# A change to a kernel

A Trainium2 kernel in raw Bass. Each change is traced through the code before it is run; then its result is given, and at the end why.

## The inputs

From the reference program:

~~~python
D_MODEL = 2048
BATCH = 1
SEQ = 256
DEPTH = 2
HEAD_DIM = 128
D_MIX = D_MODEL
A_VDIM = 2 * HEAD_DIM
A_HEADS = (D_MIX // 2) // A_VDIM
B_HEADS = (D_MIX // 4) // HEAD_DIM
C_HEADS = (D_MIX // 4) // HEAD_DIM
IDX_HEADS = 16
IDX_DIM = 128
D_FF = 4 * D_MODEL
N_BUCKETS = 32
MAX_DISTANCE = 128
N_BIAS_HEADS = A_HEADS + C_HEADS
TOPK_CAP = 256
Q_BLOCK = 128
ALPHA = (2 * DEPTH) ** 0.25
INIT_BETA = (8 * DEPTH) ** -0.25
LN_EPS = 1e-5
RMS_EPS = 1e-5
NEG_INF = -1e30
SPLIT_SIZES = [
    A_HEADS * 2 * HEAD_DIM,
    A_HEADS * 2 * HEAD_DIM,
    A_HEADS * A_VDIM,
    B_HEADS * HEAD_DIM,
    B_HEADS * HEAD_DIM,
    B_HEADS * HEAD_DIM,
    C_HEADS * HEAD_DIM,
    C_HEADS * HEAD_DIM,
    C_HEADS * HEAD_DIM,
    IDX_HEADS * IDX_DIM,
    IDX_DIM,
    IDX_HEADS,
]
N_IN = sum(SPLIT_SIZES)
SPLIT_POINTS = [int(v) for v in np.cumsum(SPLIT_SIZES)[:-1]]
kernel_name = 'hybrid_diff_stickbreak_dsa_deepnorm'
_drawn_inputs = setup_inputs
def setup_inputs(seed: int = 0) -> dict:
    key = jax.random.key(seed)
    ks = jax.random.split(key, 16)
    f32 = jnp.float32
    x = jax.random.normal(ks[0], (BATCH, SEQ, D_MODEL), f32)
    w_in = jax.random.normal(ks[1], (DEPTH, D_MODEL, N_IN), f32) * D_MODEL ** -0.5
    w_out = jax.random.normal(ks[2], (DEPTH, D_MIX, D_MODEL), f32) * (D_MIX ** -0.5 * INIT_BETA)
    lam_vecs = jax.random.normal(ks[3], (DEPTH, 4, HEAD_DIM), f32) * 0.1
    a_norm_g = 1.0 + 0.02 * jax.random.normal(ks[4], (DEPTH, A_VDIM), f32)
    b_norm_g = 1.0 + 0.02 * jax.random.normal(ks[5], (DEPTH, B_HEADS * HEAD_DIM), f32)
    c_norm_g = 1.0 + 0.02 * jax.random.normal(ks[6], (DEPTH, C_HEADS * HEAD_DIM), f32)
    idx_k_norm_g = 1.0 + 0.02 * jax.random.normal(ks[7], (DEPTH, IDX_DIM), f32)
    idx_k_norm_b = 0.02 * jax.random.normal(ks[8], (DEPTH, IDX_DIM), f32)
    ln1_g = 1.0 + 0.02 * jax.random.normal(ks[9], (DEPTH, D_MODEL), f32)
    ln1_b = 0.02 * jax.random.normal(ks[10], (DEPTH, D_MODEL), f32)
    w_up = jax.random.normal(ks[11], (DEPTH, D_MODEL, D_FF), f32) * D_MODEL ** -0.5
    w_down = jax.random.normal(ks[12], (DEPTH, D_FF, D_MODEL), f32) * (D_FF ** -0.5 * INIT_BETA)
    ln2_g = 1.0 + 0.02 * jax.random.normal(ks[13], (DEPTH, D_MODEL), f32)
    ln2_b = 0.02 * jax.random.normal(ks[14], (DEPTH, D_MODEL), f32)
    rel_bias = 0.2 * jax.random.normal(ks[15], (N_BUCKETS, N_BIAS_HEADS), f32)
    return {'x': x, 'w_in': w_in, 'w_out': w_out, 'lam_vecs': lam_vecs,
            'a_norm_g': a_norm_g, 'b_norm_g': b_norm_g, 'c_norm_g': c_norm_g,
            'idx_k_norm_g': idx_k_norm_g, 'idx_k_norm_b': idx_k_norm_b,
            'ln1_g': ln1_g, 'ln1_b': ln1_b, 'w_up': w_up, 'w_down': w_down,
            'ln2_g': ln2_g, 'ln2_b': ln2_b, 'rel_bias': rel_bias}
def setup_inputs(seed=0):
    import zlib
    import numpy as np
    out = dict(_drawn_inputs(seed))
    spreads = {}
    factors = {'a_norm_g': 7.092, 'b_norm_g': 7.67, 'c_norm_g': 6.163, 'idx_k_norm_b': 2.836}
    for name, (base, spread) in spreads.items():
        noise = np.random.default_rng([zlib.crc32(name.encode()), seed]).standard_normal(out[name].shape)
        drawn = base * np.exp(spread * noise) if base else spread * noise
        out[name] = __import__('jax').numpy.asarray(drawn.astype(out[name].dtype))
    for name, factor in factors.items():
        out[name] = (out[name] * factor).astype(out[name].dtype)
    return out
~~~

## The kernel

This version passes the check below. Parts that the changes do not touch are left out, as marked.

~~~python
import math
from contextlib import ExitStack
import concourse.bass as bass
import numpy as np
from concourse import mybir
F32 = mybir.dt.float32
F32R = mybir.dt.float32r
ALU = mybir.AluOpType
ACT = mybir.ActivationFunctionType
AX_X = mybir.AxisListType.X
P = 128
LN_EPS = 1e-5
RMS_EPS = 1e-5
NEG_INF = -1e30
TAKEN = -3e38
N_BUCKETS = 32
MAX_DISTANCE = 128
IDX_HEADS = 16
TOPK_CAP = 256
COLS = 512
PAIR = 2
RING = 4
WARM = 9
WARM_FIRST = 4
AHEAD = 2
def bucket_of(dist):
    half = N_BUCKETS // 2
    if dist < half:
        return max(dist, 0)
    f = np.float32
    large = half + int(f(np.log(f(dist) / f(half))) / f(math.log(MAX_DISTANCE / half)) * f(N_BUCKETS - half))
    return min(large, N_BUCKETS - 1)
def build(nc, x, w_in, w_out, lam_vecs, a_norm_g, b_norm_g, c_norm_g, idx_k_norm_g, idx_k_norm_b,
          ln1_g, ln1_b, w_up, w_down, ln2_g, ln2_b, rel_bias, out):
    _, SEQ, D = x.shape
    DEPTH, _, N_IN = w_in.shape
    D_FF = w_up.shape[2]
    HD = lam_vecs.shape[2]
    N_BIAS = rel_bias.shape[1]
    A_HEADS = D // 2 // (2 * HD)
    TOP_K = min(TOPK_CAP, SEQ // 4)
    SCALE = HD ** -0.5
    IDX_SCALE = IDX_HEADS ** -0.5 * HD ** -0.5
    ALPHA = (2 * DEPTH) ** 0.25
    LAM_INIT = [0.8 - 0.6 * math.exp(-0.3 * layer) for layer in range(DEPTH)]
    KT = D // P
    UNITS = KT // PAIR
    TT = SEQ // P
    HC = COLS // P
    LOAD = 4
    LOADS = KT // LOAD
# ... lines 52 to 54 left out
    A_Q, A_K, A_V, B_Q, B_K, B_V, C_Q, C_K, C_V, I_Q, I_K, I_W, END = at_
    assert END == N_IN
    KW = END - I_K
    IDX_CHUNKS = IDX_HEADS // HC
    KINDS = ["C", "A", "A", "B"]
    G = len(KINDS)
    MIX_ROWS = [3 * D // 4 // P, 0, D // 4 // P, D // 2 // P]
    PROJ = [("token", C_V, COLS), ("token", I_K, KW)] + [("feature", I_Q + i * COLS, COLS) for i in range(IDX_CHUNKS)]
    IKW, IDX0 = 1, 2
    QCH, KCH, VCH = [], [], []
# ... lines 65 to 71 left out
    SOFT = [KCH[g] + 1 for g in range(G)]
    N_PROJ = len(PROJ)
    N_OUT = D // COLS
    OUT0 = N_PROJ
    MLP0 = OUT0 + N_OUT
    QUARTERS = D_FF // D
    UPS = D // COLS
    Q_CHUNKS = UPS + N_OUT
    NC = MLP0 + QUARTERS * Q_CHUNKS
    LAST_OUT, LAST_DOWN = MLP0 - 1, NC - 1
    ALL_KEYS = TOP_K
    FROM = [ALL_KEYS if IDX0 <= c % NC < IDX0 + IDX_CHUNKS else 0 for c in range(DEPTH * NC)]
    DOWN_LAST0 = NC - N_OUT
    ALL = DEPTH * NC
    KIND, WIDTH = [], []
    for layer in range(DEPTH):
# ... lines 88 to 91 left out
    CLOSING = [c % NC in (LAST_OUT, LAST_DOWN) for c in range(ALL)]
    OPENING = [c > 0 and c % NC in (0, MLP0) for c in range(ALL)]
    BANKS, USES, used = [], [], [0] * HC
# ... lines 95 to 102 left out
    FEATS = [sum(k == "feature" for k in KIND[:c]) for c in range(ALL)]
    UPS_BEFORE = [sum(KIND[d] == "feature" and d % NC >= MLP0 for d in range(c)) for c in range(ALL)]
    HID_L = QUARTERS * KT - (HC - TT)
    N_SOFT = (G - 1) * TT
    PIECES = [(0, PAIR)] + [(PAIR, HC)] + [(HC * j, HC * (j + 1)) for j in range(1, LOADS)]
    TURN_AT = [None, None, 0, 2, 4]
    FIRST_SPLITS = [(0,), (1, 2), (3, 4), (5, 6), (7,)]
    def x_count(e, t, j):
        return TT * len(PIECES) + 2 * LOADS * (e - 1) + LOADS * t + j + 1
    def first_count(p, t):
        return TT * p + t + 1
    def norm_count(n, t, j):
        return 2 * LOADS * n + LOADS * t + j + 1
    def hidden_count(layer, quarter, k):
        n = k + 1 if quarter > 0 else TT if k < HC else TT + k - HC + 1
        return layer * HID_L + (quarter * KT - (HC - TT) if quarter > 0 else 0) + n
    with ExitStack() as ctx:
        def sb(name, shape, dt=F32):
            return ctx.enter_context(nc.sbuf_tensor(name, shape, dt))
        def sem(name):
            return ctx.enter_context(nc.semaphore(name))
# ... lines 124 to 127 left out
        act_b = sb("act_b", [P, KT, 2, SEQ], F32R)
        y = sb("y", [P, TT, D])
        q_t = sb("q_t", [P, HC, SEQ])
# ... lines 131 to 137 left out
        k_idx_t = sb("k_idx_t", [P, SEQ])
# ... lines 139 to 157 left out
        nmr = sb("nmr", [P, TT])
        park = sb("park", [P, 2 * PAIR, COLS], F32R)
        b_col = sb("b_col", [P, (2 * DEPTH - 1) * KT])
        sumsq = sb("sumsq", [P, 4])
        neg_max = sb("neg_max", [P, TT, HC])
        denom = sb("denom", [P, TT, HC])
        r_den = sb("r_den", [P, TT, HC])
        pw = ctx.enter_context(nc.psum_tensor("pw", [P, HC, COLS], F32))
        pa = ctx.enter_context(nc.psum_tensor("pa", [P, HC, COLS], F32))
        skew = nc.dram_tensor("skew", [P * N_BIAS, 3 * P], F32, kind="Internal").ap()
# ... lines 168 to 170 left out
        S0 = work[:, 0:512].rearrange("p (h k) -> p h k", h=HC)
        S1 = work[:, 512:1536].rearrange("p (h k) -> p h k", h=HC)
        rows = work[:, 0:1024].rearrange("p (t n) -> p t n", t=TT)
        mid = work[:, 1536:3072]
        junk = work[:, 3072:4096]
        top = work[:, 3072:4608]
        pd0 = work[:, 2304:2560].rearrange("p (h k) -> p h k", h=2)
        pd1 = work[:, 2560:3072].rearrange("p (h k) -> p h k", h=2)
        ln_g, ln_b = work[:, 0:D], work[:, D:2 * D]
        lam_in = work[:, 4096:4096 + 4 * HD]
        lam_pairs = lam_in.rearrange("p (m two d) -> p m two d", two=2, d=HD)
        lam_products = work[:, 3072:3072 + 2 * HD].rearrange("p (m d) -> p m d", d=HD)
        b_rows = half[0:(2 * DEPTH - 1) * KT, 0, 0:P]
        hidden = k_t
        hidden_rows = v_r
        vec = work[:, 0:3072].rearrange("p (h j) -> p h j", h=N_BIAS)
        x_landed = [sem(f"x_landed{p}") for p in range(len(PIECES))]
        first_k_landed = sem("first_k_landed")
        first_k_hi = sem("first_k_hi")
        first_k_lo = sem("first_k_lo")
        landed = [sem(f"landed{s}") for s in range(LOADS)]
        first_landed = [sem(f"first_landed{u}") for u in range(UNITS)]
        hi_ready = sem("hi_ready")
        lo_ready = sem("lo_ready")
        unit_free = sem("unit_free")
        bank_full = [sem(f"bank_full{b}") for b in range(HC)]
        bank_free = [sem(f"bank_free{b}") for b in range(HC)]
        half_copied = sem("half_copied")
        b_landed = sem("b_landed")
# ... lines 200 to 206 left out
        mix_hi = sem("mix_hi")
        mix_ready = sem("mix_ready")
        rows_relu = sem("rows_relu")
        ht_ps = sem("ht_ps")
        hid_ready = sem("hid_ready")
        b_hi = sem("b_hi")
        b_ready = sem("b_ready")
        kidx_var = sem("kidx_var")
        kidx_seed = sem("kidx_seed")
        kidx_ready = sem("kidx_ready")
        kidx_ps = sem("kidx_ps")
        kidx_sb = sem("kidx_sb")
        idx_ps = sem("idx_ps")
        idx_relu = sem("idx_relu")
        idx_added = sem("idx_added")
        scores_ps = sem("scores_ps")
        logits_ready = sem("logits_ready")
        exp_done = sem("exp_done")
        diff_ready = sem("diff_ready")
        pt_ps = sem("pt_ps")
        pt_sb = sem("pt_sb")
        z_ps = sem("z_ps")
        z_abs = sem("z_abs")
        log1p_done = sem("log1p_done")
        keep_ready = sem("keep_ready")
# ... lines 232 to 258 left out
        N_CONSTS = 4
        class Steps:
            def __init__(self, eng, semaphore):
                self.eng, self.sem, self.n = eng, semaphore, 0
            def did(self, ins):
                ins.then_inc(self.sem, 1)
                self.n += 1
            def wait(self):
                self.eng.wait_ge(self.sem, self.n)
        OPEN_HOME = [("park", 0, None), ("act_b", 0, 1), ("act_b", 1, 3), ("ring", 0, 4), ("ring", 1, 5), ("act_b", 2, 5),
                     ("ring", 2, 6), ("ring", 3, 7)]
        OPEN_IN_SLOT = [u for u, (where, _, _) in enumerate(OPEN_HOME) if where == "ring"]
# ... lines 271 to 283 left out
        def unit_hi(c, u):
            return unit_home(c, u, 0)
        def unit_lo(c, u):
            return unit_home(c, u, 1)
        def before_unit(c, u):
            if CLOSING[c] and u < RING:
                return c - N_OUT, UNITS - 1
            if CLOSING[c]:
                return c - 1, u
            if OPENING[c]:
                v = OPEN_HOME[u][2]
                return (c - 1, v) if v is not None else (-1, 0)
            if u >= RING:
                return c, u - RING
            return c - 1, OPEN_IN_SLOT[u] if c > 0 and OPENING[c - 1] else u + RING
# ... lines 299 to 306 left out
            def load(c, s, src):
                if c > 0:
                    sp.wait_ge(lo_ready, (c - 1) * UNITS + LOAD // PAIR * (s + 1))
                nc.sync.dma_start(raw[:, LOAD * s:LOAD * (s + 1), 0:WIDTH[c]], src).then_inc(landed[s], 16)
            def load_offsets():
                for layer in range(DEPTH):
                    for i, src in enumerate((ln1_b, ln2_b)):
                        n = 2 * layer + i
                        if n < 2 * DEPTH - 1:
                            nc.sync.dma_start(half[n * KT:(n + 1) * KT, 0, 0:P],
                                              src[layer:layer + 1, :].rearrange("l (k p) -> (l k) p", p=P)).then_inc(b_landed, 16)
            def load_gains(layer):
                if layer > 0:
                    sp.wait_ge(rows_ready, TT * G * layer)
                for dst, src in ((g_a, a_norm_g), (g_b, b_norm_g), (g_c, c_norm_g), (g_ik, idx_k_norm_g), (b_ik, idx_k_norm_b)):
                    nc.sync.dma_start(dst, src[layer:layer + 1, :].broadcast_to([P, src.shape[1]])).then_inc(gains_landed, 16)
                nc.sync.dma_start(lam_in, lam_vecs.rearrange("l m d -> l (m d)")[layer:layer + 1, :].broadcast_to([P, 4 * HD])) \
                    .then_inc(lam_landed, 16)
            _, col0, width0 = PROJ[0]
            def load_x(p):
                cols = slice(PIECES[p][0] * P, PIECES[p][1] * P)
                nc.sync.dma_start(y[:, :, cols], x_v[:, :, cols]).then_inc(x_landed[p], 16)
# ... lines 329 to 369 left out
            def mask(dst, cols, compare, base, mult, step_, fill, init):
                nonlocal n_step
                nc.gpsimd.memset(dst, init).then_inc(pool_step, 1)
                n_step += 1
                pool.wait_ge(pool_step, n_step)
                return nc.gpsimd.affine_select(out=dst, in_=dst, compare_op=compare, fill=fill, base=base,
                                               pattern=[[step_, cols]], channel_multiplier=mult)
# ... lines 377 to 403 left out
            def load_ln(layer, g, b):
                for dst, src in ((ln_g, g), (ln_b, b)):
                    nc.gpsimd.dma_start(dst, src[layer:layer + 1, :].broadcast_to([P, D])).then_inc(ln_landed, 16)
# ... lines 407 to 418 left out
        def _(pe):
            def wait_bank(c, b):
                if USES[c][b] > 0:
                    pe.wait_ge(bank_free[b], USES[c][b])
            def feature_unit(c, u):
                hi, lo = unit_hi(c, u), unit_lo(c, u)
# ... lines 425 to 442 left out
            def token_k(c, u, t, src, i):
                hi, lo, width, b = unit_hi(c, u), unit_lo(c, u), WIDTH[c], BANKS[c][t]
                k = PAIR * u + i
                x_hi, x_lo = src[:, k, 0, t * P:(t + 1) * P], src[:, k, 1, t * P:(t + 1) * P]
                nc.tensor.matmul(pw[:, b, 0:width], x_hi, hi[:, i, :], start=(k == 0), stop=False)
                nc.tensor.matmul(pw[:, b, 0:width], x_hi, lo[:, i, :], start=False, stop=False)
                return nc.tensor.matmul(pw[:, b, 0:width], x_lo, hi[:, i, :], start=False, stop=(k == KT - 1))
            def token_tile(c, u, t, src):
                b = BANKS[c][t]
                if u == 0:
                    wait_bank(c, b)
                for i in range(PAIR):
                    last = token_k(c, u, t, src, i)
                if u == UNITS - 1:
                    last.then_inc(bank_full[b], 1)
                elif t == TT - 1:
                    last.then_inc(unit_free, 1)
# ... lines 460 to 475 left out
            def token_unit(c, u, src):
                pe.wait_ge(lo_ready, c * UNITS + u + 1)
                for t in range(TT):
                    token_tile(c, u, t, src)
            def turn_first(p, t):
                pe.wait_ge(x_landed[p], 16)
                n = TT * p + t
                if n >= HC:
                    pe.wait_ge(a_ready, n - HC + 1)
                k0, k1 = PIECES[p]
                for k in range(k0, k1):
                    last = nc.tensor.transpose(pa[:, n % HC, (k - k0) * P:(k - k0 + 1) * P], y[:, t, k * P:(k + 1) * P], ident[:])
                last.then_inc(xt_ps, 1)
            def turn_x(e, t, j):
                pe.wait_ge(gained, norm_count(e - 1, t, j))
                if t > 0:
                    pe.wait_ge(a_ready, x_count(e, t - 1, j))
                for i in range(HC):
                    last = nc.tensor.transpose(pa[:, j, i * P:(i + 1) * P],
                                               y[:, t, (HC * j + i) * P:(HC * j + i + 1) * P], ident[:])
                last.then_inc(xt_ps, 1)
            def turn_hidden(layer, t):
                pe.wait_ge(rows_relu, TT * layer + t + 1)
                for i in range(HC):
                    last = nc.tensor.transpose(pa[:, t, i * P:(i + 1) * P], hidden_rows[:, t, i * P:(i + 1) * P], ident[:])
                last.then_inc(ht_ps, 1)
            def taken(c):
                b = BANKS[c][-1]
                pe.wait_ge(bank_free[b], USES[c][b] + 1)
            def turn_offsets():
                pe.wait_ge(b_landed, 16 * (2 * DEPTH - 1))
                n = (2 * DEPTH - 1) * KT
                nc.tensor.transpose(pa[:, 3, SEQ:SEQ + n], b_rows, ident[0:n, 0:n]).then_inc(b_turned, 1)
            def turn_k_idx(layer):
                pe.wait_ge(kidx_ready, layer + 1)
                for t in range(TT):
                    last = nc.tensor.transpose(pa[:, 3, t * P:(t + 1) * P], ikw[:, t, 0:HD], ident[:])
                last.then_inc(kidx_ps, 1)
            def row_products(keys, done):
                for h in range(HC):
                    last = nc.tensor.matmul(pa[:, 0, h * P:(h + 1) * P], q_t[:, h, 0:P], keys(h)[:, 0:P], start=True, stop=True)
                last.then_inc(done, 1)
                for h in range(HC):
                    last = nc.tensor.matmul(pa[:, 1 + h // 2, h % 2 * SEQ:(h % 2 + 1) * SEQ], q_t[:, h, P:SEQ], keys(h),
                                            start=True, stop=True)
                last.then_inc(done, 1)
            def index_logits(layer, i):
                taken(layer * NC + IDX0 + i)
                if i == 0:
                    pe.wait_ge(kidx_sb, layer + 1)
                else:
                    pe.wait_ge(idx_relu, TT * IDX_CHUNKS * layer + TT * i)
                row_products(lambda h: k_idx_t[:], idx_ps)
            def scores(layer, g):
                taken(layer * NC + KCH[g])
                if g == 0:
                    pe.wait_ge(idx_relu, TT * IDX_CHUNKS * (layer + 1))
                else:
                    pe.wait_ge(mix_ready, TT * (G * layer + g))
                if KINDS[g] != "B":
                    row_products(lambda h: k_t[:, h, :], scores_ps)
                    return
                for h in range(HC):
                    nc.tensor.matmul(pa[:, h // 2, h % 2 * SEQ:(h % 2 + 1) * SEQ], k_t[:, h, 0:P], q_t[:, h, :],
                                     start=True, stop=True)
                for h in range(HC):
                    last = nc.tensor.matmul(pa[:, 2, h * P:(h + 1) * P], k_t[:, h, P:SEQ], q_t[:, h, P:SEQ],
                                            start=True, stop=True)
                last.then_inc(z_ps, 1)
            def log_after(layer):
                pe.wait_ge(keep_ready, layer + 1)
                keep1 = top[:, 1024:1536].rearrange("p (h t) -> p h t", h=HC)
                for b in range(2):
                    nc.tensor.matmul(pa[:, b, :], later[:], top[:, b * COLS:(b + 1) * COLS], start=True, stop=False)
                    nc.tensor.matmul(pa[:, b, :].rearrange("p (h t) -> p h t", h=2)[:, :, P:SEQ], ones[:],
                                     keep1[:, 2 * b:2 * b + 2, :], start=False, stop=True)
                nc.tensor.matmul(pa[:, 2, :], later[:], top[:, 1024:1536], start=True, stop=True).then_inc(after_ps, 1)
            def turn_probs(layer, g):
                heads = HC if KINDS[g] == "C" else 2
# ... lines 555 to 587 left out
            def turn_rows(layer, g):
                for t in range(TT):
                    pe.wait_ge(rows_ready, TT * (G * layer + g) + t + 1)
                    for i in range(HC):
                        last = nc.tensor.transpose(pa[:, 2 + t, i * P:(i + 1) * P], rows[:, t, i * P:(i + 1) * P], ident[:])
                    last.then_inc(ot_ps, 1)
            def close_block(c, e):
                for t in range(TT):
                    for u in range(UNITS):
                        if t == 0:
                            pe.wait_ge(lo_ready, c * UNITS + u + 1)
                        token_tile(c, u, t, act_b)
                        if t > 0 and e < 2 * DEPTH and u >= UNITS - 3:
                            turn_x(e, 0, u - (UNITS - 3))
# ... lines 602 to 687 left out
            def warm(n):
                for _ in range(n):
                    nc.tensor.matmul(pw[:, HC - 1, 0:P], ones[:], ones[:], start=True, stop=True)
# ... lines 691 to 701 left out
        def _(act):
            steps = Steps(act, act_step)
            nc.scalar.preload_act_table_set("natural_log_exp_and_others")
            def split_hi(c, u):
# ... lines 706 to 713 left out
                elif before >= 0:
                    b = BANKS[before][-1]
                    act.wait_ge(bank_full[b], USES[before][b] + 1)
                i = 0
                if c == 0 and u == 0:
# ... lines 719 to 722 left out
            def copy_halves(c):
                for n, b in enumerate(BANKS[c]):
                    act.wait_ge(bank_full[b], USES[c][b] + 1)
                    n_tok = SEQ - FROM[c]
                    nc.scalar.activation(half[:, n, FROM[c]:SEQ], pw[:, b, n_tok:2 * n_tok], ACT.Copy).then_inc(half_copied, 1)
            def hidden_hi(c):
                k0 = HC * ((c % NC - MLP0) % Q_CHUNKS)
                for n in range(HC):
                    act.wait_ge(hid_ready, HC * UPS_BEFORE[c] + n + 1)
                    nc.scalar.activation(act_b[:, k0 + n, 0, :], hidden[:, n, :], ACT.Copy).then_inc(b_hi, 1)
            def turned_hidden_hi(layer, t):
                act.wait_ge(ht_ps, TT * layer + t + 1)
                nc.scalar.activation(act_b[:, 0:HC, 0, t * P:(t + 1) * P], pa[:, t, :].rearrange("p (i t) -> p i t", i=HC),
                                     ACT.Copy).then_inc(b_hi, 1)
            def take_first(p, t):
                act.wait_ge(xt_ps, first_count(p, t))
                k0, k1 = PIECES[p]
                nc.scalar.activation(act_a[:, k0:k1, 0, t * P:(t + 1) * P],
                                     pa[:, (TT * p + t) % HC, 0:(k1 - k0) * P].rearrange("p (i t) -> p i t", i=k1 - k0),
                                     ACT.Copy).then_inc(a_hi, 1)
            def first_chunk():
                act.wait_ge(first_k_landed, 16)
                nc.scalar.activation(unit_hi(0, 0)[:, 0:1, :], raw[:, 0:1, 0:WIDTH[0]], ACT.Copy).then_inc(first_k_hi, 1)
                for p, units in enumerate(FIRST_SPLITS):
                    for t in range(TT):
                        take_first(p, t)
                    for u in units:
                        split_hi(0, u)
            def take_x(e, t, j):
                act.wait_ge(xt_ps, x_count(e, t, j))
                for i in range(HC):
                    k = HC * j + i
                    last = nc.scalar.activation(act_a[:, k, 0, t * P:(t + 1) * P], pa[:, j, i * P:(i + 1) * P], ACT.Identity,
                                                bias=b_col[:, (e - 1) * KT + k:(e - 1) * KT + k + 1])
                last.then_inc(a_hi, 1)
            def power(dst, ln, src, scale):
                steps.did(nc.scalar.activation(ln, src, ACT.Ln, bias=eps[:], scale=scale))
                steps.wait()
                return nc.scalar.activation(dst, ln, ACT.Exp, scale=-0.5)
            def index_relu(layer, i):
                for t in range(TT):
                    n = TT * (IDX_CHUNKS * layer + i) + t + 1
                    act.wait_ge(idx_ps, n)
                    if i > 0:
                        act.wait_ge(idx_added, n - TT)
                    lo, hi = (0, 1) if t == 0 else (1, 3)
                    nc.scalar.activation(s_all[:, lo * COLS:hi * COLS], pa[:, lo:hi, :].rearrange("p b n -> p (b n)"), ACT.Relu) \
                        .then_inc(idx_relu, 1)
            def exps(layer, g, t):
                act.wait_ge(logits_ready, N_SOFT * layer + TT * g + t + 1)
                s = (S0, S1)[t]
                for h in range(HC):
                    last = nc.scalar.activation(s[:, h, :], s[:, h, :], ACT.Exp, bias=neg_max[:, t, h:h + 1],
                                                accum_out=denom[:, t, h:h + 1])
                last.then_inc(exp_done, 1)
            def copy_probs(layer, g):
                heads = HC if KINDS[g] == "C" else 2
                for t in range(TT):
                    act.wait_ge(pt_ps, N_SOFT * layer + TT * g + t + 1)
                    n = heads * P * (t + 1)
                    o = heads * P * t
                    nc.scalar.activation(mid[:, o:o + n], pa[:, t:HC, :].rearrange("p b n -> p (b n)")[:, 0:n], ACT.Copy) \
                        .then_inc(pt_sb, 1)
            def stick_abs(layer):
                act.wait_ge(z_ps, layer + 1)
                nc.scalar.activation(mid, pa[:, 0:3, :].rearrange("p b n -> p (b n)"), ACT.Abs, scale=SCALE).then_inc(z_abs, 1)
            def stick_log1p(layer):
                act.wait_ge(z_abs, layer + 1)
                steps.did(nc.scalar.activation(mid, mid, ACT.Exp, scale=-1.0))
                steps.wait()
                nc.scalar.activation(mid, mid, ACT.Ln, bias=1.0).then_inc(log1p_done, 1)
            def stick_exp(layer):
                act.wait_ge(log_a, layer + 1)
                nc.scalar.activation(mid, mid, ACT.Exp).then_inc(a_exp, 1)
# ... lines 797 to 812 left out
            def take_rows(layer, g):
                for t in range(TT):
                    act.wait_ge(ot_ps, TT * (G * layer + g) + t + 1)
                    nc.scalar.activation(act_b[:, HC * g:HC * (g + 1), 0, t * P:(t + 1) * P],
                                         pa[:, 2 + t, :].rearrange("p (i t) -> p i t", i=HC), ACT.Copy).then_inc(mix_hi, 1)
            def norm_seed(n, t):
                act.wait_ge(var_ready, TT * n + t + 1)
                power(seed[:, t:t + 1], seed_ln[:, t:t + 1], mv[:, t, 1:2], 1.0).then_inc(ln_seed, 1)
            def centre(n, t, j):
                act.wait_ge(rstd_ready, TT * n + t + 1)
                piece = y[:, t, j * COLS:(j + 1) * COLS]
                nc.scalar.activation(piece, piece, ACT.Identity, bias=nmr[:, t:t + 1], scale=rstd[:, t:t + 1]) \
                    .then_inc(centred, 1)
# ... lines 826 to 859 left out
            def mixer(layer):
                for lc in range(MLP0):
# ... lines 862 to 871 left out
                    for u in range(UNITS):
                        split_hi(c, u)
                        if u == AHEAD - 1 and lc > 0 and KIND[c - 1] == "feature":
                            copy_halves(c - 1)
                        if (lc, u) == (IKW + 1, 4):
                            act.wait_ge(kidx_var, layer + 1)
                            power(seed[:, 0:TT], seed_ln[:, 0:TT], mv[:, :, 1], 1.0).then_inc(kidx_seed, 1)
                        if (lc, u) == (IDX0 + 1, 0):
                            act.wait_ge(kidx_ps, layer + 1)
                            if layer == 0:
                                act.wait_ge(b_turned, 1)
                                nc.scalar.activation(b_col[:], pa[:, 3, SEQ:SEQ + (2 * DEPTH - 1) * KT], ACT.Copy) \
                                    .then_inc(b_col_ready, 1)
                            nc.scalar.activation(k_idx_t[:], pa[:, 3, 0:SEQ], ACT.Copy).then_inc(kidx_sb, 1)
                        if (lc, u) == (IDX0 + 1, 1):
                            act.wait_ge(lam_sum, layer + 1)
                            nc.scalar.activation(lam[:], lam[:], ACT.Exp).then_inc(lam_exp, 1)
                        if IDX0 < lc <= IDX0 + IDX_CHUNKS and u == 5:
                            if c == IDX0 + 1:
                                act.wait_ge(bias_ready, 1)
                            index_relu(layer, lc - 1 - IDX0)
                        for g in range(G):
                            v = SOFT[g]
                            if (lc, u) == (v + 1, 4) and KINDS[g] != "B":
                                copy_probs(layer, g)
                            if (lc, u) == (v + 1, 1) and KINDS[g] == "B":
                                stick_exp(layer)
                            if (lc, u) == (v + 1, 6):
                                square_sums(layer, g)
                            if (lc, u) == (v + 2, 0):
# ... lines 902 to 934 left out
        def _(dve):
            steps = Steps(dve, dve_step)
            V = nc.vector
            def did(ins):
                steps.did(ins)
            def split_lo(c, u):
                i = 0
                if c == 0 and u == 0:
                    i = 1
                dve.wait_ge(hi_ready, c * UNITS + u + 1)
                V.tensor_tensor(unit_lo(c, u)[:, i:PAIR, :], raw[:, PAIR * u + i:PAIR * (u + 1), 0:WIDTH[c]],
                                unit_hi(c, u)[:, i:PAIR, :].bitcast(F32), ALU.subtract).then_inc(lo_ready, 1)
            def full(c, b):
                dve.wait_ge(bank_full[b], USES[c][b] + 1)
            def add_halves(c, dst):
                for n, b in enumerate(BANKS[c]):
                    dve.wait_ge(half_copied, HC * FEATS[c] + n + 1)
                    V.tensor_tensor(dst[:, n, FROM[c]:SEQ], pw[:, b, 0:SEQ - FROM[c]], half[:, n, FROM[c]:SEQ], ALU.add) \
                        .then_inc(bank_free[b], 1)
            def take_values(c, t):
                b = BANKS[c][t]
                full(c, b)
                V.tensor_copy(v_r[:, t, :], pw[:, b, :]).then_inc(bank_free[b], 1)
            def take_hidden(c):
                k0 = HC * ((c % NC - MLP0) % Q_CHUNKS)
                layer, quarter = c // NC, (c % NC - MLP0) // Q_CHUNKS
                for n, b in enumerate(BANKS[c]):
                    dve.wait_ge(half_copied, HC * FEATS[c] + n + 1)
                    V.tensor_tensor(hidden[:, n, :], pw[:, b, 0:SEQ], half[:, n, :], ALU.add).then_inc(bank_free[b], 1)
                    dve.wait_ge(bank_free[b], USES[c][b] + 1)
                    V.scalar_tensor_tensor(out=hidden[:, n, :], in0=hidden[:, n, :], scalar=0.0, in1=hidden[:, n, :],
                                           op0=ALU.max, op1=ALU.mult).then_inc(hid_ready, 1)
# ... lines 967 to 971 left out
            def take_hidden_rows(c, t):
                b = BANKS[c][t]
                full(c, b)
                did(V.tensor_scalar(hidden_rows[:, t, :], pw[:, b, :], 0.0, None, ALU.max))
                steps.wait()
                V.tensor_tensor(hidden_rows[:, t, :], hidden_rows[:, t, :], pw[:, b, :], ALU.mult).then_inc(bank_free[b], 1)
                dve.wait_ge(bank_free[b], USES[c][b] + 1)
                dve.sem_inc(rows_relu, 1)
            def turned_hidden_lo(layer, t):
                dve.wait_ge(b_hi, HID_L * layer + t + 1)
                V.tensor_tensor(act_b[:, 0:HC, 1, t * P:(t + 1) * P], pa[:, t, :].rearrange("p (i t) -> p i t", i=HC),
                                act_b[:, 0:HC, 0, t * P:(t + 1) * P].bitcast(F32), ALU.subtract).then_inc(b_ready, 1)
            def add_to_y(c, n, t, with_stats):
                first = c % NC < MLP0 + Q_CHUNKS
# ... lines 986 to 988 left out
                if first:
                    if c >= MLP0:
                        dve.wait_ge(offset_done, TT * LOADS * (c // NC * 2 + (c % NC >= MLP0)))
                    V.scalar_tensor_tensor(out=piece, in0=piece, scalar=ALPHA, in1=pw[:, b, :], op0=ALU.mult, op1=ALU.add) \
                        .then_inc(bank_free[b], 1)
                else:
                    V.tensor_tensor(piece, piece, pw[:, b, :], ALU.add).then_inc(bank_free[b], 1)
                if with_stats:
                    dve.wait_ge(bank_free[b], USES[c][b] + 1)
                    did(V.bn_stats(stats[:, t, n, :], piece))
            def take_first_lo(p, t):
                dve.wait_ge(a_hi, first_count(p, t))
                k0, k1 = PIECES[p]
                V.tensor_tensor(act_a[:, k0:k1, 1, t * P:(t + 1) * P],
                                pa[:, (TT * p + t) % HC, 0:(k1 - k0) * P].rearrange("p (i t) -> p i t", i=k1 - k0),
                                act_a[:, k0:k1, 0, t * P:(t + 1) * P].bitcast(F32), ALU.subtract).then_inc(a_ready, 1)
            def first_chunk():
                dve.wait_ge(first_k_hi, 1)
                V.tensor_tensor(unit_lo(0, 0)[:, 0:1, :], raw[:, 0:1, 0:WIDTH[0]],
                                unit_hi(0, 0)[:, 0:1, :].bitcast(F32), ALU.subtract).then_inc(first_k_lo, 1)
                for p, units in enumerate(FIRST_SPLITS):
                    for t in range(TT):
                        take_first_lo(p, t)
                    for u in units:
                        split_lo(0, u)
            def take_x_lo(e, t, j):
                dve.wait_ge(a_hi, x_count(e, t, j))
                for i in range(HC):
                    k = HC * j + i
                    last = V.scalar_tensor_tensor(out=act_a[:, k, 1, t * P:(t + 1) * P], in0=pa[:, j, i * P:(i + 1) * P],
                                                  scalar=b_col[:, (e - 1) * KT + k:(e - 1) * KT + k + 1],
                                                  in1=act_a[:, k, 0, t * P:(t + 1) * P].bitcast(F32),
                                                  op0=ALU.add, op1=ALU.subtract)
                last.then_inc(a_ready, 1)
            def residual_offset(n, i):
                t, j = divmod(i, LOADS)
                cols = slice(j * COLS, (j + 1) * COLS)
                dve.wait_ge(gained, norm_count(n, t, j))
                V.tensor_tensor(y[:, t, cols], y[:, t, cols], ln_b[:, cols], ALU.add).then_inc(offset_done, 1)
            def refine(lo, hi, src, scale, eps_value):
                did(V.tensor_scalar(var[:, lo:hi], src, scale, eps_value, ALU.mult, ALU.add))
                did(V.tensor_tensor(step[:, lo:hi], seed[:, lo:hi], seed[:, lo:hi], ALU.mult))
                steps.wait()
                did(V.tensor_tensor(step[:, lo:hi], step[:, lo:hi], var[:, lo:hi], ALU.mult))
                steps.wait()
                did(V.tensor_scalar(step[:, lo:hi], step[:, lo:hi], -0.5, 1.5, ALU.mult, ALU.add))
                steps.wait()
                did(V.tensor_tensor(rstd[:, lo:hi], step[:, lo:hi], seed[:, lo:hi], ALU.mult))
                steps.wait()
            def aggregate(t):
                steps.wait()
                V.bn_aggr(mv[:, t, :], stats[:, t, :, :].rearrange("p a b -> p (a b)")).then_inc(var_ready, 1)
            def scales(n, t):
                dve.wait_ge(ln_seed, TT * n + t + 1)
                refine(t, t + 1, mv[:, t, 1:2], 1.0, LN_EPS)
                V.scalar_tensor_tensor(out=nmr[:, t:t + 1], in0=mv[:, t, 0:1], scalar=-1.0, in1=rstd[:, t:t + 1],
                                       op0=ALU.mult, op1=ALU.mult).then_inc(rstd_ready, 1)
            def gain(n, t, j):
                cols = slice(j * COLS, (j + 1) * COLS)
                dve.wait_ge(ln_landed, 32 * (n + 1))
                dve.wait_ge(centred, norm_count(n, t, j))
                V.tensor_tensor(y[:, t, cols], y[:, t, cols], ln_g[:, cols], ALU.mult).then_inc(gained, 1)
            def last_gain(n, t, j):
                cols = slice(j * COLS, (j + 1) * COLS)
                dve.wait_ge(var_ready, TT * n + t + 1)
                V.scalar_tensor_tensor(out=y[:, t, cols], in0=y[:, t, cols], scalar=mv[:, t, 0:1], in1=ln_g[:, cols],
                                       op0=ALU.subtract, op1=ALU.mult).then_inc(gained, 1)
            def last_offset(n, t, j):
                cols = slice(j * COLS, (j + 1) * COLS)
                dve.wait_ge(gained, norm_count(n, t, j))
                V.scalar_tensor_tensor(out=y[:, t, cols], in0=y[:, t, cols], scalar=rstd[:, t:t + 1], in1=ln_b[:, cols],
                                       op0=ALU.mult, op1=ALU.add).then_inc(out_ready[t][j], 1)
            def lambda_sums(layer):
                dve.wait_ge(lam_landed, 16 * (layer + 1))
                did(V.tensor_tensor(lam_products, lam_pairs[:, :, 0, :], lam_pairs[:, :, 1, :], ALU.mult))
                steps.wait()
                V.tensor_reduce(lam[:], lam_products, AX_X, ALU.add).then_inc(lam_sum, 1)
            def lambda_value(layer):
                dve.wait_ge(lam_exp, layer + 1)
                did(V.tensor_scalar(neg_lam[:], lam[:, 1:2], lam[:, 0:1], neg_init[:, layer:layer + 1],
                                    ALU.subtract, ALU.add))
            def take_ikw(c):
                for t in range(TT):
# ... lines 1072 to 1074 left out
                    steps.wait()
                    V.tensor_tensor(ikw[:, t, :], ikw[:, t, :], pw[:, b, 0:KW], ALU.add).then_inc(bank_free[b], 1)
                    dve.wait_ge(bank_free[b], USES[c][b] + 1)
                    did(V.bn_stats(stats[:, t, 0, :], ikw[:, t, 0:HD]))
                steps.wait()
# ... lines 1080 to 1082 left out
            def norm_k_idx(layer):
# ... lines 1084 to 1086 left out
                for t in range(TT):
                    did(V.tensor_scalar(ikw[:, t, 0:HD], ikw[:, t, 0:HD], mv[:, t, 0:1], rstd[:, t:t + 1],
                                        ALU.subtract, ALU.mult))
                did(V.tensor_scalar(ikw[:, :, HD:KW], ikw[:, :, HD:KW], IDX_SCALE, None, ALU.mult))
                steps.wait()
                for t in range(TT):
                    did(V.tensor_tensor(ikw[:, t, 0:HD], ikw[:, t, 0:HD], g_ik, ALU.mult))
                steps.wait()
                for t in range(TT):
                    last = V.tensor_tensor(ikw[:, t, 0:HD], ikw[:, t, 0:HD], b_ik, ALU.add)
                last.then_inc(kidx_ready, 1)
            score_t = (score[:, 0:P], score[:, P:3 * P])
            causal_t = (causal[:, P:2 * P], causal[:])
            def index_add(layer, i):
                for t in range(TT):
                    done = TT * (IDX_CHUNKS * layer + i) + t + 1
                    dve.wait_ge(idx_relu, done)
                    for h in range(HC):
                        head = HC * i + h
                        if head > 0:
                            steps.wait()
                        ins = V.scalar_tensor_tensor(out=score_t[t], in0=(S0, S1)[t][:, h, :],
                                                     scalar=ikw[:, t, HD + head:HD + head + 1],
                                                     in1=score_t[t] if head > 0 else causal_t[t],
                                                     op0=ALU.mult, op1=ALU.add)
                        if h < HC - 1:
                            did(ins)
                        else:
                            ins.then_inc(idx_added, 1)
                            dve.wait_ge(idx_added, done)
            def top_k_round():
                for t in range(TT):
                    did(V.max(best[:, t, :], score_t[t]))
                steps.wait()
                for t in range(TT):
                    did(V.match_replace(score_t[t], best[:, t, :], score_t[t], TAKEN))
                steps.wait()
            def penalty():
                did(V.tensor_scalar(score[:], score[:], TAKEN / 2, NEG_INF, ALU.is_gt, ALU.mult))
                steps.wait()
                did(V.memset(score[0:ALL_KEYS, 0:P], 0.0))
                steps.wait()
            def logits(layer, g, t):
                kind = KINDS[g]
                s = (S0, S1)[t]
# ... lines 1132 to 1147 left out
                steps.wait()
                V.tensor_reduce(neg_max[:, t, :], s, AX_X, ALU.max, negate=True).then_inc(logits_ready, 1)
            def difference(layer, g, t):
                dve.wait_ge(exp_done, N_SOFT * layer + TT * g + t + 1)
# ... lines 1152 to 1162 left out
            def scale_rows(layer, g):
                did(V.reciprocal(r_den[:].rearrange("p t h -> p (t h)"), denom[:].rearrange("p t h -> p (t h)")))
                steps.wait()
                for t in range(TT):
                    dve.wait_ge(o_ps, TT * (G * layer + g) + t + 1)
                    V.tensor_tensor(rows[:, t, :].rearrange("p (h d) -> p h d", h=HC),
                                    pa[:, t, :].rearrange("p (h d) -> p h d", h=HC),
                                    r_den[:, t, :].unsqueeze(2).broadcast_to([P, HC, HD]), ALU.mult).then_inc(rows_scaled, 1)
# ... lines 1171 to 1189 left out
            def take_rows_lo(layer, g):
                for t in range(TT):
                    dve.wait_ge(mix_hi, TT * (G * layer + g) + t + 1)
                    V.tensor_tensor(act_b[:, HC * g:HC * (g + 1), 1, t * P:(t + 1) * P],
                                    pa[:, 2 + t, :].rearrange("p (i t) -> p i t", i=HC),
                                    act_b[:, HC * g:HC * (g + 1), 0, t * P:(t + 1) * P].bitcast(F32), ALU.subtract) \
                        .then_inc(mix_ready, 1)
            diag0 = slice(0, P)
            def stick_scale(layer):
                dve.wait_ge(z_abs, layer + 1)
                did(V.tensor_scalar(s_all, pa[:, 0:3, :].rearrange("p b n -> p (b n)"), SCALE, None, ALU.mult))
            def stick_logs(layer):
                dve.wait_ge(log1p_done, layer + 1)
                steps.wait()
                did(V.scalar_tensor_tensor(out=top, in0=s_all, scalar=0.0, in1=mid, op0=ALU.max, op1=ALU.add))
                did(V.scalar_tensor_tensor(out=mid, in0=s_all, scalar=0.0, in1=mid, op0=ALU.min, op1=ALU.subtract))
                steps.wait()
                mask_later(top).then_inc(keep_ready, 1)
            def mask_later(buf):
                d0 = buf[:, 0:1024].rearrange("p (h t) -> p h t", h=HC)[:, :, diag0]
                d1 = buf[:, 1024:1536].rearrange("p (h t) -> p h t", h=HC)
                m = below[:].unsqueeze(1).broadcast_to([P, HC, P])
                did(V.tensor_tensor(d0, d0, m, ALU.mult))
                return V.tensor_tensor(d1, d1, m, ALU.mult)
            def stick_log_a(layer):
                dve.wait_ge(after_ps, layer + 1)
                V.tensor_tensor(mid, mid, pa[:, 0:3, :].rearrange("p b n -> p (b n)"), ALU.subtract).then_inc(log_a, 1)
            def stick_mask(layer):
                dve.wait_ge(a_exp, layer + 1)
                mask_later(mid).then_inc(a_masked, 1)
# ... lines 1220 to 1262 left out
            def mixer(layer):
                for lc in range(MLP0):
# ... lines 1265 to 1274 left out
                    for u in range(UNITS):
# ... lines 1276 to 1280 left out
                        if (lc, u) == (OUT0, 1):
                            stick_log_a(layer)
                        if u == AHEAD - 1 and lc > 0:
                            if lc - 1 == IKW:
                                take_ikw(c - 1)
                            elif KIND[c - 1] == "feature":
                                add_halves(c - 1, k_t if lc - 1 in KCH else q_t)
                            elif lc - 1 < OUT0:
                                for t in range(TT):
                                    take_values(c - 1, t)
                            else:
                                for t in range(TT):
                                    add_to_y(c - 1, lc - 1 - OUT0, t, True)
                        if (lc, u) == (IKW + 1, 5):
                            norm_k_idx(layer)
                        if (lc, u) == (IKW + 1, 6):
                            lambda_sums(layer)
                        if (lc, u) == (IKW + 2, 4):
                            lambda_value(layer)
                        if IDX0 < lc <= IDX0 + IDX_CHUNKS and u == 6:
                            index_add(layer, lc - 1 - IDX0)
                        at = (lc - IDX0 - IDX_CHUNKS) * UNITS + u - 7
                        if 0 <= at < TOP_K // 8:
                            top_k_round()
                        if at == TOP_K // 8:
                            penalty()
                        for g in range(G):
                            v = SOFT[g]
                            kind = KINDS[g]
                            if kind == "A" and (lc, u) == (v + 1, 0):
                                difference(layer, g, 1)
                            if kind == "B" and (lc, u) == (v + 1, 2):
# ... lines 1313 to 1319 left out
                            if kind != "B":
                                if (lc, u) == (v, 5):
                                    logits(layer, g, 0)
                                if (lc, u) == (v, 6):
                                    logits(layer, g, 1)
                            if kind == "A" and (lc, u) == (v, 7):
                                difference(layer, g, 0)
# ... lines 1327 to 1379 left out
_INS = ['x', 'w_in', 'w_out', 'lam_vecs', 'a_norm_g', 'b_norm_g', 'c_norm_g', 'idx_k_norm_g', 'idx_k_norm_b',
        'ln1_g', 'ln1_b', 'w_up', 'w_down', 'ln2_g', 'ln2_b', 'rel_bias']
def kernel(**inputs):
# ... lines 1383 to 1388 left out
    for name in _INS:
        a = _np.ascontiguousarray(inputs[name])
        arrays[f"in_{name}_dram"] = a
        args.append(nc.dram_tensor(f"in_{name}_dram", a.shape, _mybir.dt.from_np(a.dtype), kind="ExternalInput").ap())
    shape = inputs['x'].shape
    args.append(nc.dram_tensor("out_0_dram", shape, _mybir.dt.from_np(_np.dtype('float32')), kind="ExternalOutput").ap())
# ... lines 1395 to 1398 left out
~~~

## The check

Each version is built for the chip and then run in the instruction-level simulator with its race detector on. The run must end, and the outputs must be finite and agree with the reference within bounds. A version can fail by a data race, a semaphore race, a deadlock, NaN or inf, wrong values, a read of memory that it has not written, or a refusal by the build. The simulator fills memory that was never written with NaN and refuses most reads of bytes that still belong to an earlier tile.

## Change 1, to the kernel above

~~~diff
--- before.py
+++ after.py
@@ -180,6 +180,8 @@
         lam_in = work[:, 4096:4096 + 4 * HD]
         lam_pairs = lam_in.rearrange("p (m two d) -> p m two d", two=2, d=HD)
         lam_products = work[:, 3072:3072 + 2 * HD].rearrange("p (m d) -> p m d", d=HD)
+        key_hi, key_lo = park[:, 0, 0:SEQ], park[:, 0, SEQ:2 * SEQ]
+        query_hi, query_lo = [act_b[:, k].rearrange("p a t -> p (a t)").rearrange("p (h t) -> p h t", h=HC) for k in (KT - 2, KT - 1)]
         b_rows = half[0:(2 * DEPTH - 1) * KT, 0, 0:P]
         hidden = k_t
         hidden_rows = v_r
@@ -216,6 +218,10 @@
         kidx_ready = sem("kidx_ready")
         kidx_ps = sem("kidx_ps")
         kidx_sb = sem("kidx_sb")
+        kidx_hi = sem("kidx_hi")
+        kidx_lo = sem("kidx_lo")
+        query_hi_ready = sem("query_hi_ready")
+        query_ready = sem("query_ready")
         idx_ps = sem("idx_ps")
         idx_relu = sem("idx_relu")
         idx_added = sem("idx_added")
@@ -523,9 +529,19 @@
                 taken(layer * NC + IDX0 + i)
                 if i == 0:
                     pe.wait_ge(kidx_sb, layer + 1)
+                    pe.wait_ge(kidx_lo, layer + 1)
                 else:
                     pe.wait_ge(idx_relu, TT * IDX_CHUNKS * layer + TT * i)
-                row_products(lambda h: k_idx_t[:], idx_ps)
+                for h in range(HC):
+                    last = nc.tensor.matmul(pa[:, 0, h * P:(h + 1) * P], q_t[:, h, 0:P], k_idx_t[:, 0:P], start=True, stop=True)
+                last.then_inc(idx_ps, 1)
+                pe.wait_ge(query_ready, IDX_CHUNKS * layer + i + 1)
+                for h in range(HC):
+                    logits = pa[:, 1 + h // 2, h % 2 * SEQ:(h % 2 + 1) * SEQ]
+                    nc.tensor.matmul(logits, query_hi[:, h, :], key_hi, start=True, stop=False)
+                    nc.tensor.matmul(logits, query_hi[:, h, :], key_lo, start=False, stop=False)
+                    last = nc.tensor.matmul(logits, query_lo[:, h, :], key_hi, start=False, stop=True)
+                last.then_inc(idx_ps, 1)
             def scores(layer, g):
                 taken(layer * NC + KCH[g])
                 if g == 0:
@@ -759,6 +775,10 @@
                 steps.did(nc.scalar.activation(ln, src, ACT.Ln, bias=eps[:], scale=scale))
                 steps.wait()
                 return nc.scalar.activation(dst, ln, ACT.Exp, scale=-0.5)
+            def split_query_hi(c):
+                for b in BANKS[c]:
+                    act.wait_ge(bank_free[b], USES[c][b] + 1)
+                nc.scalar.activation(query_hi, q_t[:, :, P:SEQ], ACT.Copy).then_inc(query_hi_ready, 1)
             def index_relu(layer, i):
                 for t in range(TT):
                     n = TT * (IDX_CHUNKS * layer + i) + t + 1
@@ -882,10 +902,13 @@
                                 act.wait_ge(b_turned, 1)
                                 nc.scalar.activation(b_col[:], pa[:, 3, SEQ:SEQ + (2 * DEPTH - 1) * KT], ACT.Copy) \
                                     .then_inc(b_col_ready, 1)
+                            nc.scalar.activation(key_hi, pa[:, 3, 0:SEQ], ACT.Copy).then_inc(kidx_hi, 1)
                             nc.scalar.activation(k_idx_t[:], pa[:, 3, 0:SEQ], ACT.Copy).then_inc(kidx_sb, 1)
                         if (lc, u) == (IDX0 + 1, 1):
                             act.wait_ge(lam_sum, layer + 1)
                             nc.scalar.activation(lam[:], lam[:], ACT.Exp).then_inc(lam_exp, 1)
+                        if IDX0 < lc <= IDX0 + IDX_CHUNKS and u == AHEAD:
+                            split_query_hi(c - 1)
                         if IDX0 < lc <= IDX0 + IDX_CHUNKS and u == 5:
                             if c == IDX0 + 1:
                                 act.wait_ge(bias_ready, 1)
@@ -1097,6 +1120,12 @@
                 last.then_inc(kidx_ready, 1)
             score_t = (score[:, 0:P], score[:, P:3 * P])
             causal_t = (causal[:, P:2 * P], causal[:])
+            def split_key_lo(layer):
+                dve.wait_ge(kidx_hi, layer + 1)
+                V.tensor_tensor(key_lo, pa[:, 3, 0:SEQ], key_hi.bitcast(F32), ALU.subtract).then_inc(kidx_lo, 1)
+            def split_query_lo(layer, i):
+                dve.wait_ge(query_hi_ready, IDX_CHUNKS * layer + i + 1)
+                V.tensor_tensor(query_lo, q_t[:, :, P:SEQ], query_hi.bitcast(F32), ALU.subtract).then_inc(query_ready, 1)
             def index_add(layer, i):
                 for t in range(TT):
                     done = TT * (IDX_CHUNKS * layer + i) + t + 1
@@ -1297,6 +1326,10 @@
                             lambda_sums(layer)
                         if (lc, u) == (IKW + 2, 4):
                             lambda_value(layer)
+                        if (lc, u) == (IDX0 + 1, 0):
+                            split_key_lo(layer)
+                        if IDX0 < lc <= IDX0 + IDX_CHUNKS and u == AHEAD:
+                            split_query_lo(layer, lc - 1 - IDX0)
                         if IDX0 < lc <= IDX0 + IDX_CHUNKS and u == 6:
                             index_add(layer, lc - 1 - IDX0)
                         at = (lc - IDX0 - IDX_CHUNKS) * UNITS + u - 7
~~~

### Trace

1. The diff, hunk by hunk.
 - Views: `key_hi`, `key_lo` are `park[:, 0, 0:256]` and `park[:, 0, 256:512]`. `query_hi`, `query_lo` are `act_b` at k = 14 and 15, each [128, 4, 128].
 - Semaphores: `kidx_hi`, `kidx_lo`, `query_hi_ready`, `query_ready`.
 - PE `index_logits`: a `kidx_lo` wait at i == 0. The first four fp32 products into pa bank 0 are kept. Then comes a `query_ready` wait, and three F32R matmuls per head go into pa banks 1 and 2.
 - ACT: `split_query_hi`, called at u == 2. `key_hi` is copied from pa bank 3 just before the `k_idx_t` copy.
 - DVE: `split_key_lo` at (IDX0 + 1, 0) reads pa bank 3. `split_query_lo` runs at u == 2.

2. Shapes. `act_b` is [P, 16, 2, 256], so `act_b[:, 14]` has 2*256 = 512 elements, viewed as 4 x 128. `q_t[:, :, P:SEQ]` is [P, 4, 128] and matches. `park` rows have 512 elements, so the two key halves fill row 0. Both buffers are F32R and the subtractions read `key_hi.bitcast(F32)`, as in `split_lo`. Stationary [128, 128] with moving [128, 256] gives [128, 256], half of a 2 KiB bank. No allocation grows.

3. Accumulation. Bank 1 takes head 0 at columns 0:256 and head 1 at 256:512. Head 0 runs start True, False, False and is complete before head 1's `start=True` clears the bank's bits. Head 1's later two matmuls add onto its own columns, where its first has set the bits. Heads 2 and 3 do the same in bank 2. The sum hi*hi + hi*lo + lo*hi drops only lo*lo, as in `token_k`. No value fault follows.

4. Are the query bytes complete when ACT reads them? FROM for these chunks is TOP_K = min(256, 64) = 64, so `add_halves` writes columns 64:256 and 128:256 is covered. `split_query_hi` waits `bank_free[b] >= USES[c][b] + 1` for every bank of the chunk, and `add_halves` on DVE raises those. DVE's read in `split_query_lo` waits `query_hi_ready`, which ACT raises after those waits. That closes the same-engine read after write by a semaphore chain, not by queue order. Counts: layer 0, i = 0 waits 1; i = 3 waits 4; layer 1, i = 0 waits 5. One increment comes per chunk on each semaphore.

5. Can a query be overwritten while PE reads it? For i = 1 ACT waits on the freed banks of chunk IDX0 + 1. These depend on `half_copied`, hence on `bank_full`, raised by PE at the end of that chunk. The PE call site of `index_logits` is left out. ACT's `index_relu` at u == 5 of that chunk needs `idx_ps` from logits i = 0, and ACT reaches the next `split_query_hi` only afterwards. ACT therefore waits for those reads directly. ACT's read of `q_t` is ordered before the next `add_halves` by the later `half_copied` increments on ACT's FIFO queue.

6. Does `act_b` k = 14, 15 hold live data? `take_rows` for g = 3 writes k = 12 to 15, after the group-3 products. The layer-0 down products read all of `act_b`, and PE issues the layer-1 index chunk after them. The `bank_full` of that chunk reaches ACT through `bank_free`. `OPEN_HOME` places three opening units in `act_b`; `unit_home` is left out, but PE must have passed the opening chunk before an index chunk fills its banks. No conflict is shown.

7. Does `park` row 0 hold live data? Unit 0 of an opening chunk lives there, and `before_unit` gives (-1, 0) for it, so `split_hi` has no wait of its own. At chunk MLP0, ACT writes `park` after having waited on the last `idx_ps`, so PE's key reads are over. In layer 1, PE reads unit 0 of chunk NC before `turn_k_idx`, and ACT writes `key_hi` only after `kidx_ps`. The missing direct wait is covered both times.

8. Does the new waiting close a cycle? DVE issues `add_halves` at u == 1; ACT waits at u == 2; DVE then waits at u == 2 on `query_hi_ready`. ACT's `copy_halves` is at u == 1, before its wait. PE waits for `query_ready`, and ACT needs `idx_ps` only at u == 5. Nothing printed runs backwards.

9. pa bank 3 at (IDX0 + 1, 0). After `kidx_ps`, ACT issues:
 `activation(key_hi, pa[:, 3, 0:SEQ]...).then_inc(kidx_hi, 1)`
 `activation(k_idx_t[:], pa[:, 3, 0:SEQ]...).then_inc(kidx_sb, 1)`.
 DVE executes `dve.wait_ge(kidx_hi, layer + 1)` and then `tensor_tensor(key_lo, pa[:, 3, 0:SEQ], ...)`. In layer 0, `kidx_hi` reaches 1 when the first copy completes. At that moment ACT starts the second copy of the same bank, all 128 partitions, and DVE is released to read the same bank. Is DVE held until `kidx_sb`? Its only wait is `kidx_hi`; `kidx_sb` is waited on by PE in `index_logits`. Is ACT held for DVE? Nothing between the two activations waits.

10. Do two reads matter? The Trainium skill's PSUM page says that two different engines on one bank and quadrant at once raise `PSUM_COLLISION`, a ScalarE read against a VectorE read included, and that the readers mostly get wrong data. The printed two-reader sites agree with that ordering. `stick_scale` waits `z_abs`, `take_rows_lo` waits `mix_hi` per bank, `take_first_lo` waits `a_hi`, and `add_halves` waits `half_copied`. In each, ACT's last read of that bank is the one that signals. Here ACT's last read of bank 3 follows the signal. The pair is unordered in both layers.

11. Remaining access to bank 3: the layer-0 `b_col` copy precedes `key_hi` on ACT and is finished when `kidx_hi` fires. Later PE products come after waits on `kidx_sb` and `kidx_lo` both. Only the pair of step 9 stays open.

12. Weighing. The query path, the borrowed `park` and `act_b` bytes, the accumulation groups and the semaphore counts all close. The open fault is the `k_idx_t` copy on ACT against `key_lo` on DVE, both reading pa bank 3 after `kidx_hi`. It comes up first in layer 0, before any index logits, and the signal itself releases DVE just as ACT goes on to its second copy. The forecast is a PSUM bank conflict reported as a data race; the remaining doubt is whether the detector counts two reads.

Verdict before the run: it fails with a data race (chance of passing: 21 in 100).

### Result

The version failed with a data race.

~~~text
PsumBankConflict: PSUM bank conflict (core 0): DVE READ(pa) and the earlier Activation READ(pa) both use PSUM bank 7, partitions 0-31, and nothing orders them: the earlier instruction is Activation instruction #41 and engine DVE is only synchronized with Activation instructions through #40.
Prior Instruction I-14934 : ACT Activation out=[dt.float32@k_idx_t_set:[[256, 128], [1, 256]]] in=[dt.float32@pa_set+1536:[[2048, 128], [1, 256]], 0, 1, 0] func=ActivationFunctionType.Copy  update:S[kidx_sb]++1
Current Instruction I-18309 : DVE TensorTensor wait:S[kidx_hi]>=1 out=[dt.float32r@park_set+256:[[2048, 128], [1, 256]]] in=[dt.float32@pa_set+1536:[[2048, 128], [1, 256]], dt.float32@park_set:[[2048, 128], [1, 256]]] op=AluOpType.subtract  update:S[kidx_lo]++1
~~~

## Trying a fix

Step 9 found it. Activation #41 is the `k_idx_t` copy raising `kidx_sb`; `kidx_hi` synchronizes DVE only through #40. Offset 1536 is pa bank 3, PSUM bank 7. The signal must come from ACT's last read, so the copies swap; PE keeps both waits.

~~~diff
--- before.py
+++ after.py
@@ -903,6 +903,6 @@
                                 nc.scalar.activation(b_col[:], pa[:, 3, SEQ:SEQ + (2 * DEPTH - 1) * KT], ACT.Copy) \
                                     .then_inc(b_col_ready, 1)
+                            nc.scalar.activation(k_idx_t[:], pa[:, 3, 0:SEQ], ACT.Copy).then_inc(kidx_sb, 1)
                             nc.scalar.activation(key_hi, pa[:, 3, 0:SEQ], ACT.Copy).then_inc(kidx_hi, 1)
-                            nc.scalar.activation(k_idx_t[:], pa[:, 3, 0:SEQ], ACT.Copy).then_inc(kidx_sb, 1)
                         if (lc, u) == (IDX0 + 1, 1):
                             act.wait_ge(lam_sum, layer + 1)
~~~

After the swap, `kidx_hi` completes behind both ACT reads on ACT's in-order queue, so DVE's read is ordered after each. PE still waits `kidx_sb` and `kidx_lo` before bank 3 can be reused. No count or space changes, and no new wait can close a cycle. What remains is a fault the first one hid: a conflict over the borrowed `act_b` or `park` bytes through left-out code, or rounding in the split products that changes the key selection. A pass is likely. Chance of passing: 83 in 100.

The patched version passed the check.

The run confirms that the swap ends the reported conflict and that no second fault shows in the simulator; the patched version was not run on a chip. It cures the fault: DVE's read now follows both ACT reads. "The signal must come from ACT's last read" is too strong: holding the `k_idx_t` copy until `kidx_lo` would order the pair too.

## Why change 1 failed

The rule that decides the case is on the Trainium skill's PSUM page: two engines may not access one bank and quadrant at once, even when both only read. Before the change, the printed reads of pa bank 3 at this place, the layer-0 `b_col` copy and the `k_idx_t` copy, were both ACT's, with no DVE read beside them.

A chip is exposed too. The same page reports that overlapping reads raise `PSUM_COLLISION`, end with status 1004 and mostly return wrong data. Here the released DVE read meets ACT's very next instruction, so overlap is likely, though not run.

The trace in hindsight. The forecast was right, and step 9 decided it. Step 12's doubt, whether two reads count, is settled by the message. Step 11 held that the earlier `b_col` copy is finished; synchronization through #40 agrees. Steps 6 and 7 leaned on left-out call sites and `unit_home`; the patched version's pass supports them in the simulator only.

To carry over. When a change adds a second reader of a PSUM bank on another engine, check that its access is ordered against every access of the first engine to the same bank and quadrant: for example by a semaphore from the last access before it, and by a wait that holds any later one. The semaphore of the instruction that produced the other operand need not cover them.
